# A change to a kernel

A Trainium2 kernel in Tile. Each change is traced through the code before it is run; then its result is given, and at the end why.

## The inputs

From the reference program:

~~~python
D_MODEL = 1024
BATCH = 1
SEQ = 512
DEPTH = 1
N_MEM = 256
HEAD_DIM = 64
NSA_HEADS = 8
NSA_KV_HEADS = 2
NSA_GROUP = NSA_HEADS // NSA_KV_HEADS
NSA_WIDTH = NSA_HEADS * HEAD_DIM
KV_WIDTH = NSA_KV_HEADS * HEAD_DIM
RWKV_HEADS = 8
RWKV_WIDTH = RWKV_HEADS * HEAD_DIM
MIX_WIDTH = NSA_WIDTH + RWKV_WIDTH
CMP_LEN = 32
CMP_STRIDE = 16
CMP_HIDDEN = 256
SEL_BLOCK = 64
SEL_TOP = 16
WINDOW = 512
Q_BLOCK = 128
DECAY_LORA = 64
AAA_LORA = 64
GATE_LORA = 128
N_BUCKETS = 32
MAX_DISTANCE = 2048
XATTN_HEADS = 4
XATTN_HEAD = D_MODEL // XATTN_HEADS
D_FF = -(-(8 * D_MODEL) // (3 * 256)) * 256
RMS_EPS = 1e-6
LNX_EPS = 64e-5
FORCE_SCORE = 1e4
NEG_SCORE = -1e9
NSA_SIZES = (NSA_WIDTH,) + (KV_WIDTH,) * 6 + (NSA_HEADS * 3,)
RWKV_SIZES = (RWKV_WIDTH,) * 3 + (DECAY_LORA, AAA_LORA, GATE_LORA)
NSA_COLS = sum(NSA_SIZES)
RWKV_COLS = sum(RWKV_SIZES)
IN_COLS = NSA_COLS + RWKV_COLS
kernel_name = 'hybrid_nsa_rwkv7_block'
~~~

The reference program's inputs, by name, type and shape:

~~~text
x: float32 [1, 512, 1024]
mem: float32 [1, 256, 1024]
rel_bias: float32 [32, 8]
norm_f_g: float32 [1024]
norm_mix_g: float32 [1, 1024]
w_in: float32 [1, 1024, 3096]
nsa_gate_b: float32 [1, 24]
cmp_pe_k: float32 [1, 32, 64]
cmp_pe_v: float32 [1, 32, 64]
cmp_k_w1: float32 [1, 2048, 256]
cmp_k_b1: float32 [1, 256]
cmp_k_w2: float32 [1, 256, 64]
cmp_v_w1: float32 [1, 2048, 256]
cmp_v_b1: float32 [1, 256]
cmp_v_w2: float32 [1, 256, 64]
rwkv_mu: float32 [1, 1792]
rwkv_w0: float32 [1, 512]
rwkv_w_up: float32 [1, 64, 512]
rwkv_a0: float32 [1, 512]
rwkv_a_up: float32 [1, 64, 512]
rwkv_g_up: float32 [1, 128, 512]
rwkv_k_k: float32 [1, 512]
rwkv_k_a: float32 [1, 512]
rwkv_r_k: float32 [1, 8, 64]
rwkv_lnx_w: float32 [1, 512]
rwkv_lnx_b: float32 [1, 512]
w_out: float32 [1, 1024, 1024]
norm_x_g: float32 [1, 1024]
norm_mem_g: float32 [1, 1024]
w_q_x: float32 [1, 1024, 1024]
w_kv_x: float32 [1, 1024, 2048]
w_o_x: float32 [1, 1024, 1024]
norm_ffn_g: float32 [1, 1024]
w_gate: float32 [1, 1024, 2816]
w_up: float32 [1, 1024, 2816]
w_down: float32 [1, 2816, 1024]
~~~

## The kernel

This version passes the check below. Parts that the changes do not touch are left out, as marked.

~~~python
import math
from contextlib import ExitStack
import numpy as np
import concourse.bass as bass
import concourse.tile as tile
from concourse import mybir
F32 = mybir.dt.float32
F32R = mybir.dt.float32r
AF = mybir.ActivationFunctionType
ALU = mybir.AluOpType
D = 1024
T = 512
NM = 256
DFF = 2816
NF = DFF // 128
KD = D // 128
RW0 = 1304
CW = -0.5 * math.exp(-0.5)
NQ, NT, NU = 26, 10, 4
C_ID, C_TRI, C_BONE, C_CEN, C_MASK, C_VAL = 0, 128, 256, 384, 512, 640
def _constants():
    p = np.arange(128)
    same = (p[:, None] // 64) == (p[None, :] // 64)
    ident = np.eye(128)
    tri = same & (p[:, None] <= p[None, :])
    bone = same * 1.0
    cen = ident - bone / 64.0
# ... lines 28 to 31 left out
    cst = np.concatenate([ident, tri, bone, cen, mask, val], axis=1).astype(np.float32)
# ... lines 33 to 38 left out
    live = dist >= 0
    oneh[bucket[live], np.arange(640)[live]] = 1.0
    oneh[32, ~live] = 1.0
    return cst, oneh
INV_LAG, CH_LAG, SC_LAG = 28.0, 0.7, 0.4
ADJ, MUL = {}, {}
class Threads:
    def __init__(self, mark, **pools):
        self.clock, self.q, self.ev, self.n, self.mark = 0.0, [], {}, 0, mark
        self.pools = pools
    def add(self, prio, name, gen, at=0.0):
        self.q.append([prio, self.n, max(at, self.clock), None, gen, name, 0])
        self.n += 1
    def done(self, ev, lag=0.0):
        self.ev[ev] = self.clock + lag
    def fits(self, t):
        return t[3] is None or (isinstance(t[3], dict) and all(self.pools[p.upper()] >= n for p, n in t[3].items()))
    def free(self, **kw):
        for p, n in kw.items():
            self.pools[p] += n
    def run(self):
        while self.q:
            for t in self.q:
                if isinstance(t[3], str) and t[3] in self.ev:
                    t[2], t[3] = max(t[2], self.ev[t[3]]) + ADJ.get(t[5].split()[0] + ":%d" % t[6], 0.0), None
            live = [t for t in self.q if self.fits(t)]
            assert live, (self.pools, [(t[5], t[6], t[3]) for t in self.q])
            ready = [t for t in live if t[2] <= self.clock]
            if not ready:
                self.clock = min(t[2] for t in live)
                continue
            t = min(ready, key=lambda t: (t[0], t[1]))
            if t[3]:
                for p, n in t[3].items():
                    if p in self.pools:
                        self.pools[p] -= n
                t[3] = None
            self.mark(t[5] + ":%d" % t[6])
            t[6] += 1
            try:
                y = next(t[4])
            except StopIteration:
                self.q.remove(t)
                continue
            if isinstance(y, (str, dict)):
                t[3] = y
            else:
                t[2] = self.clock + y * MUL.get(t[5].split()[0], 1.0) + ADJ.get(t[5].split()[0] + ":%d" % t[6], 0.0)
def _body(ctx, tc, I, out, dbg=None, upto=99, mark=lambda s: None):
    nc = tc.nc
    V, A, G, PE = nc.vector, nc.scalar, nc.gpsimd, nc.tensor
    ps1 = bass.MemoryType.PSUM
    cp = ctx.enter_context(tc.tile_pool(name="cp", bufs=1))
    pp = ctx.enter_context(tc.tile_pool(name="pp", bufs=1))
    qp = ctx.enter_context(tc.tile_pool(name="qp", bufs=1, space=ps1))
    dp = ctx.enter_context(tc.tile_pool(name="dp", bufs=1, space=bass.MemoryType.DRAM))
    cnt = [0]
    def nm(s):
        cnt[0] += 1
        return f"{s}_{cnt[0]}"
    def mk(tag, bufs):
        def f(shape=(128, 512), dt=F32, n=tag):
            return pp.tile(list(shape), dt, tag=tag, bufs=bufs, name=nm(n))
        return f
    def mkp(tag, bufs, w=512):
        def f(shape=None, n=tag):
            return qp.tile(list(shape or (128, w)), F32, tag=tag, bufs=bufs, name=nm(n))
        return f
# ... lines 107 to 116 left out
    tS = mk("st", 12)
    pA, pB, pC, pD, pS = mkp("A", 2), mkp("B", 2), mkp("C", 1), mkp("D", 1), mkp("S", 2)
    v32 = lambda t: t.bitcast(F32)
    th = Threads(mark, Q=NQ - 7, T=NT, U=NU, K=3, S=2)
    def small(shape, n):
        return cp.tile(list(shape), F32, tag=nm(n), name=nm(n))
    def after(ins, first):
        tc.add_manual_dep(ins.ins, first.ins.name,
                          mybir.DependencyInfo(mybir.DependencyClass.NoSync, mybir.DependencyReason.DATA), reason="order")
        return ins
    last = [None]
    def pin(ins, cost):
        if last[0] is not None:
            after(ins, last[0])
        last[0] = ins
        th.clock += cost
        return ins
    def now(ins):
        return after(ins, last[0]) if last[0] is not None else ins
    def free(ap):
        n = 1
        for d in ap.shape[1:]:
            n *= d
        return n
    def mm(o, l, r, start, stop):
        m, n = free(l), free(r)
        if l.dtype == F32R:
            c = (0.055 if m <= 64 else 0.107) if n <= 128 else n * 0.000422
        elif m <= 32:
            c = 0.04
        elif m <= 64:
            c = max(0.08, n * 0.0009 + 0.02)
        else:
            c = max(0.214, n * 0.00168)
        return pin(PE.matmul(o, lhsT=l, rhs=r, start=start, stop=stop, skip_group_check=True), c)
    def tr(o, i, idn):
        return pin(PE.transpose(o, i, idn), 0.109 if i.shape[0] > 64 else 0.056)
    def D_(name, ap):
        if dbg is not None and name in dbg:
            nc.sync.dma_start(dbg[name], ap)
    def bcast(src, n, off=0, parts=128):
        return bass.AP(tensor=src.tensor, offset=src.offset + off, ap=[[0, parts], [1, n]])
    mark("params")
    def gain(n):
        g = tQ([128, 1024], n="gain")
        return g, A.dma_start(g, bcast(I[n], 1024))
    xt = [tQ([128, 1024], n="x") for _ in range(4)]
    cst = small([128, 641], "cst")
    x_load = lambda i: nc.sync.dma_start(xt[i], I["x"][0, i * 128:(i + 1) * 128, :])
    x_load(0)
    gmix, _ = gain("norm_mix_g")
    x_load(1)
    A.dma_start(cst, I["cst"])
    x_load(2)
    x_load(3)
    ident, tri = cst[:, 0:128], cst[:, 128:256]
    bones, cen, mask2 = cst[:, 256:384], cst[:, 384:512], cst[:, 512:640]
    valid0 = cst[:, 640:641]
    rows = tT([70, 128], n="rows")
    plist = [("rwkv_mu", 14), ("rwkv_k_k", 4), ("rwkv_k_a", 4), ("rwkv_r_k", 4),
             ("rwkv_a0", 4), ("rwkv_lnx_w", 4), ("rwkv_lnx_b", 4),
             ("cmp_pe_k", 16), ("cmp_pe_v", 16)]
    off = {}
    r0 = 0
    for n, k in plist:
        off[n] = r0
        r0 += k
    pcol = small([128, 70], "pcol")
    col = lambda n, k: pcol[:, off[n] + k:off[n] + k + 1]
    omu, oka, ha0, kst = small([128, 14], "omu"), small([128, 4], "oka"), small([128, 4], "ha0"), small([128, 2], "kst")
    bones_r = cp.tile([128, 128], F32R, tag="bones_r", name="bones_r")
    G.memset(kst[:, 0:1], -0.5)
    G.memset(kst[:, 1:2], 64e-5)
    mhalf = kst[:, 0:1]
    def param_loads():
        for n, k in plist:
            a = I[n][0]
            if len(a.shape) == 2:
                a = a.rearrange("a b -> (a b)")
            nc.sync.dma_start(rows[off[n]:off[n] + k, :], a.rearrange("(k p) -> k p", p=128))
        nc.sync.dma_start(aup[64:128, :], I["rwkv_a_up"][0])
        nc.sync.dma_start(wup[0:64, :], I["rwkv_w_up"][0])
        nc.sync.dma_start(wup[64:65, :], I["rwkv_w0"])
        nc.sync.dma_start(gb, bcast(I["nsa_gate_b"], 24))
    def params():
        pt = pB(n="pt")
        tr(pt[:, :70], rows, ident[:70, :70])
        V.tensor_copy(pcol, pt[:, :70])
        V.tensor_scalar(omu, pcol[:, 0:14], -1.0, 1.0, op0=ALU.mult, op1=ALU.add)
        V.tensor_scalar(oka, pcol[:, off["rwkv_k_a"]:off["rwkv_k_a"] + 4], -1.0, 1.0, op0=ALU.mult, op1=ALU.add)
        V.tensor_scalar(ha0, pcol[:, off["rwkv_a0"]:off["rwkv_a0"] + 4], 0.5, None, op0=ALU.mult)
        V.tensor_copy(bones_r, bones)
    def rstd(x):
        sq, ss = [tT(n="sq") for _ in range(2)], tS([128, 2], n="ss")
        A.activation(sq[0], x[:, 0:512], AF.Square, accum_out=ss[:, 0:1])
        V.tensor_tensor_reduce(out=sq[1], in0=x[:, 512:1024], in1=x[:, 512:1024], scale=1.0, scalar=D * 1e-6,
                               op0=ALU.mult, op1=ALU.add, accum_out=ss[:, 1:2])
        V.tensor_scalar(ss[:, 0:1], ss[:, 0:1], ss[:, 1:2], 1.0 / D, op0=ALU.add, op1=ALU.mult)
        G.tensor_tensor(ss[:, 1:2], ss[:, 0:1], mhalf, op=ALU.pow)
        return ss[:, 1:2]
    def scaled(x, g, keep):
        r = rstd(x)
        ys = []
        for h in range(2):
            hs = slice(h * 512, h * 512 + 512)
            y = tT(n="xs") if keep else x[:, hs]
            if h == 0:
                V.scalar_tensor_tensor(y, x[:, hs], r, g[:, hs], op0=ALU.mult, op1=ALU.mult)
            else:
                A.activation(y, x[:, hs], AF.Copy, scale=r)
                G.tensor_tensor(y, y, g[:, hs], op=ALU.mult)
            ys.append(y)
        return ys
    def flip(ys, dst):
        for h in range(2):
            p = pB([128, 4, 128], n="tr")
            for k in range(4):
                tr(p[:, k], ys[h][:, k * 128:(k + 1) * 128], ident)
            for z, (H, L) in enumerate(dst(h)):
                n = H.shape[1]
                split(H, L, p[:, z * n:z * n + n])
            yield 0
    def norm_tile(x, g, dst, keep):
        ys = scaled(x, g, keep)
        th.free(T=2)
        yield 4.0
        yield from flip(ys, dst)
    def split(H, L, src, eng=None):
        A.copy(H, src)
        (eng or V).tensor_sub(L, src, v32(H))
    class Feat:
        def __init__(self, *HL):
            self.HL, self.per = HL, KD // len(HL)
        def h(self, k, sl=slice(None), z=0):
            return self.HL[k // self.per][z][:, k % self.per, sl]
        def l(self, k, sl=slice(None)):
            return self.h(k, sl, 1)
        def dst(self, i):
            sl = slice(i * 128, (i + 1) * 128)
            def f(h):
                if self.per == KD:
                    return [[x[:, h * 4:h * 4 + 4, sl] for x in self.HL[0]]]
                n = len(self.HL) // 2
                return [[x[:, :, sl] for x in p] for p in self.HL[h * n:h * n + n]]
            return f
    def qpair(n):
        t = tQ([128, 2, 512], F32R, n=n)
        return t[:, 0, :], t[:, 1, :]
    def wload(parts, kt, cols, dst=None, eng=None):
        w = tW([128, kt, cols], n="w")
        for sl, c0, s in parts:
            now(nc.sync.dma_start(w[sl, :, c0:c0 + s.shape[2]], s))
        def halves():
            h, l = dst or (tH([128, kt, cols], F32R, n="wh"), tL([128, kt, cols], F32R, n="wl"))
            split(h, l, w, eng)
            return h, l
        return halves
    ALLP = slice(0, 128)
    def wcols(name, c0, n, k0=0, k1=KD):
        return I[name][0].rearrange("(k p) c -> p k c", p=128)[:, k0:k1, c0:c0 + n]
    def proj(p, W, xn, sl=slice(0, T)):
        WH, WL = W
        for k in range(KD):
            mm(p[:, sl], WH[:, k, :], xn.h(k, sl), k == 0, False)
            mm(p[:, sl], WH[:, k, :], xn.l(k, sl), False, False)
            mm(p[:, sl], WL[:, k, :], xn.h(k, sl), False, k == KD - 1)
            yield 0
    def bulk(items, then):
        todo = [i for i in items if i[0]]
        raw, W = {}, {}
        def load(n):
            if n < len(todo):
                if len(todo[n]) > 2:
                    yield todo[n][2]
                raw[n] = todo[n][0]()
        def halves(n):
            if n < len(todo):
                W[n] = raw[n]()
        yield from load(0)
        then()
        yield from load(1)
        halves(0)
        n = 0
        for ld, run, *_ in items:
            if ld:
                halves(n + 1)
                yield from load(n + 2)
                yield from run(W[n])
                n += 1
            else:
                yield from run(None)
    def feat_item(parts, xn, fin, bank=None, need=None):
        def ld():
            return wload(parts, KD, 128)
        def run(W):
            p = (bank or pA)(n="pj")
            yield from proj(p, W, xn())
            if need:
                yield need
            fin(p)
        return ld, run
    def duo(xn, ev, one, two):
        def ld():
            a, b = wload(one[0], KD, 128), wload(two[0], KD, 128)
            return lambda: [a(), b()]
        def run(W):
            p = [one[1](n="pj"), two[1](n="pj")]
            for h in range(2):
                for i in range(2):
                    yield f"{ev}{2 * h + i}"
                for z in range(2):
                    yield from proj(p[z], W[z], xn(), slice(h * 256, h * 256 + 256))
            for z, x in enumerate((one, two)):
                if len(x) > 3:
                    yield x[3]
                x[2](p[z])
        return ld, run
    xn = Feat([tX([128, KD, T], F32R, n="xn") for _ in range(2)])
    xn1 = lambda: xn
    def start():
        ys = [scaled(xt[i], gmix, False) for i in range(4)]
        yield 6.0
        for i in range(4):
            yield from flip(ys[i], xn.dst(i))
            th.done(f"xn{i}", 1.5)
            yield 1.0
        th.free(Q=5)
        params()
    def mix(p, m, o):
        tmp = tT(n="tmp")
        G.memset(tmp[:, 0:1], 0.0)
        A.activation(tmp[:, 1:512], p[:, 0:511], AF.Copy, scale=col("rwkv_mu", m))
        V.scalar_tensor_tensor(o, p, omu[:, m:m + 1], tmp, op0=ALU.mult, op1=ALU.add)
    sgd = small([128, 512], "sgd")
    lw, ld_ = tQ([128, 2, 512], n="lw"), tQ([128, 2, 512], n="ld")
    aup, wup, wdad, thd = lw[:, 0], lw[0:65, 1], ld_[:, 0], ld_[0:65, 1]
    def lora_fin(p):
        mix(p, 12, wdad)
        G.memset(thd[64:65, :], 1.0)
        A.activation(thd[0:64, :], wdad[0:64, :], AF.Tanh)
        th.done("lora", 3.0)
    def gd_fin(p):
        mix(p, 13, sgd)
        A.activation(sgd, sgd, AF.Tanh, scale=0.5)
        G.tensor_scalar(sgd, sgd, 0.5, 0.5, op0=ALU.mult, op1=ALU.add)
    AR, AM, BKt, VT, rkv = {}, {}, {}, {}, {}
    oT = {}
    WC = small([128, 4, 8], "WC")
    def bsum(x, n, al):
        H, L = al(dt=F32R, n="bh"), al(dt=F32R, n="bl")
        split(H, L, x)
        yield 2.5
        p = pS(n=n)
        mm(p, bones_r, H, True, False)
        mm(p, bones_r, L, False, True)
        yield p
    def rkv_item(j, m):
        def fin(p):
            o = tT(n="rkv")
            mix(p, 4 * m + j, o)
            rkv[j, m] = o
            th.done(f"rkv{j}{m}", 2.0)
        return feat_item([(ALLP, 0, wcols("w_in", RW0 + 512 * m + j * 128, 128))], xn1, fin, need=dict(T=1))
    ndr = dp.tile([128, 32, 32], F32, name="ndr")
    ndv = ndr.rearrange("(h e j c) s t -> h e j s c t", h=2, e=2, j=4, c=8)
    bdr = dp.tile([4, 128, 512], F32, name="bdr")
    def rwkv_pair(j):
        c8 = lambda x: x.rearrange("p (c t) -> p c t", c=8)
        yield "lora"
        if j > 0:
            yield f"pt{j - 1}"
        yield dict(T=2, s=1)
        p = pS(n="z")
        for i in range(4):
            mm(p[:, i * 128:(i + 1) * 128], thd[:, i * 128:(i + 1) * 128], wup[:, j * 128:(j + 1) * 128], True, True)
        tw = tT(n="thw")
        A.activation(tw, p, AF.Tanh, scale=0.5)
        p = pS(n="za")
        mm(p, aup[64:128, j * 128:(j + 1) * 128], wdad[64:128, :], True, True)
        av = tT(n="a")
        A.activation(av, p, AF.Tanh, bias=ha0[:, j:j + 1], scale=0.5)
        G.tensor_scalar(tw, tw, 1.0, None, op0=ALU.add)
        G.tensor_scalar(av, av, 0.5, 0.5, op0=ALU.mult, op1=ALU.add)
        yield 4.0
        yield dict(s=1)
        p = pS(n="cum")
        for i in range(4):
            mm(p[:, i * 128:(i + 1) * 128], tw[:, i * 128:(i + 1) * 128], tri, True, True)
        wi = tI([128, 8, 65], n="winc")
        G.memset(wi[:, :, 0:1], 1.0)
        A.activation(wi[:, :, 1:65], c8(p), AF.Exp, scale=CW)
        winc, wexc = wi[:, :, 1:65], wi[:, :, 0:64]
        winv = c8(tw)
        A.activation(winv, c8(p), AF.Exp, scale=-CW)
        if j == 3:
            th.free(Q=2)
# ... lines 413 to 415 left out
        yield dict(U=3)
        sq = tU(n="sq")
        A.activation(sq, k_, AF.Square, scale=col("rwkv_k_k", j))
        bs = bsum(sq, "ss", tU)
        yield next(bs)
        yield dict(T=1, Q=2, s=1)
        p = next(bs)
        th.free(U=2)
        ri = sq
        V.tensor_scalar(ri, p, 1e-24, None, op0=ALU.max)
        A.activation(ri, ri, AF.Ln)
        A.activation(ri, ri, AF.Exp, scale=-0.5)
        kk = tT(n="kk")
        V.scalar_tensor_tensor(kk, k_, col("rwkv_k_k", j), ri, op0=ALU.mult, op1=ALU.mult)
        ar = tQ([128, 8, 128], n="AR")
        bk = tQ([128, 8, 2, 64], n="BK")
        V.scalar_tensor_tensor(ar[:, :, 0:64], c8(kk), -1.0, wexc, op0=ALU.mult, op1=ALU.mult)
        V.tensor_mul(kk, kk, av)
        V.tensor_mul(bk[:, :, 0, :], c8(kk), winv)
        km = av
        V.tensor_scalar(km, av, col("rwkv_k_a", j), oka[:, j:j + 1], op0=ALU.mult, op1=ALU.add)
        V.tensor_mul(km, km, k_)
        V.tensor_mul(bk[:, :, 1, :], c8(km), winv)
        th.free(T=2, U=1)
        th.done(f"pt{j}")
        yield f"rkv{j}0"
        r_ = rkv[j, 0]
        V.tensor_mul(ar[:, :, 64:128], c8(r_), winc)
        AR[j] = ar
        t = kk
        V.scalar_tensor_tensor(t, r_, col("rwkv_r_k", j), km, op0=ALU.mult, op1=ALU.mult)
        th.free(T=2)
        yield dict(U=2)
        bs = bsum(t, "bon", tU)
        yield next(bs) + 6.0
        yield f"rkv{j}2"
        yield dict(s=1)
        p = next(bs)
        th.free(U=2)
        v_ = rkv[j, 2]
        V.tensor_mul(t, p, v_)
        now(nc.sync.dma_start(bdr[j], t))
        th.free(T=1)
        yield dict(Q=2)
        am2 = []
        for e in range(2):
            am = tQ([128, 8, 128], n="AM")
            sl = slice(e * 64, e * 64 + 64)
            for hf in range(2):
                p = pB(n="sc")
                for c in range(4):
                    cc = hf * 4 + c
                    for o in range(2):
                        mm(p[o * 64:o * 64 + 64, c * 128:(c + 1) * 128], bk[sl, cc, o ^ e, :], ar[sl, cc, :], True, True)
                V.tensor_tensor(am[:, hf * 4:hf * 4 + 4, :], p.rearrange("p (c t) -> p c t", c=4),
                                mask2.rearrange("p (o t) -> p o t", o=1).broadcast_to([128, 4, 128]), op=ALU.mult)
# ... lines 472 to 478 left out
        yield dict(Q=1)
# ... lines 480 to 483 left out
        th.free(Q=1)
        yield 4.0
        yield dict(Q=1)
# ... lines 487 to 496 left out
        th.free(Q=1)
# ... lines 498 to 508 left out
        th.free(T=1)
# ... lines 510 to 512 left out
    def inverse():
        yield dict(Q=2, U=4)
# ... lines 515 to 525 left out
        ydr = dp.tile([128, 32, 32], F32, name="ydr")
        V.tensor_copy(nb[0:64], yb[0:64].rearrange("p s t -> p t s"))
        xdr = dp.tile([64, 32, 32], F32, name="xdr")
# ... lines 529 to 531 left out
        th.free(Q=2)
# ... lines 533 to 544 left out
        LT = {}
# ... lines 546 to 575 left out
    HEADS = [(j, e, e * 64) for j in range(4) for e in range(2)]
    def chain():
        yield "vt"
        def own(q):
            p = pS([128, 2, 4, 64], n="zv")
            for c in (2 * q, 2 * q + 1):
                for j, e, o in HEADS:
                    r = slice(64 - o, 128 - o)
                    mm(p[o:o + 64, c % 2, j, :], AM[j][e][r, c, 0:64], VT[c // 4][r, c % 4, j, :], True, True)
            z = tU([128, 2, 4, 64], n="zv")
            A.copy(z, p)
            return z
        yield dict(s=1)
# ... lines 589 to 591 left out
        S = None
        for c in range(8):
# ... lines 594 to 596 left out
            if c > 0:
                for j, e, o in HEADS:
                    mm(p[o:o + 64, 0, j, :], AR[j][o:o + 64, c, 0:64], S[o:o + 64, j, :], True, True)
                Z = t1([128, 4, 64], n="Z")
                V.tensor_add(Z, p[:, 0], zv[:, c % 2])
                yield CH_LAG
            else:
                Z = zv[:, 0]
# ... lines 605 to 628 left out
            S = Sn
            yield CH_LAG
        th.done("chain", 1.0)
        th.free(Q=16, U=4)
        yield dict(Q=1)
# ... lines 634 to 664 left out
        th.free(Q=3)
# ... lines 666 to 686 left out
    KK = []
    def k_item(br):
        def fin(p):
            if br == 0:
                KK.extend(tQ([128, 2, 512], F32R, n="K") for _ in range(2))
            split(KK[0][:, br, :], KK[1][:, br, :], p)
        return feat_item([(ALLP, 0, wcols("w_in", (768, 1024)[br], 128))], xn1, fin, need=None if br else dict(Q=2))
# ... lines 694 to 696 left out
    def vg_item(k0, k1):
        def ld():
            return wload([(ALLP, 0, wcols("w_in", 896, 128, k0, k1)), (ALLP, 128, wcols("w_in", 1152, 152, k0, k1))], k1 - k0, 280)
        def run(W):
            WH, WL = W
            if k0 == 0:
                yield dict(S=2)
                vacc.extend([pA(n="vg"), pA(n="vg"), pS(n="vg"), pS(n="vg")])
            for i in range(4):
                sl = slice(i * 128, i * 128 + 128)
                o = vacc[i][:, 0:280]
                for k in range(k0, k1):
                    mm(o, xn.h(k, sl), WH[:, k - k0, :], k == 0, False)
                    mm(o, xn.h(k, sl), WL[:, k - k0, :], False, False)
                    mm(o, xn.l(k, sl), WH[:, k - k0, :], False, k == KD - 1)
                    yield 0
            if k1 == KD:
                yield dict(Q=1)
                Vt.append(tQ([128, 4, 256], n="Vt"))
                for i in range(4):
                    A.copy(Vt[0][:, i, :], vacc[i][:, 0:256])
                    V.tensor_add(gates[:, i, :], vacc[i][:, 256:280], gb)
                g2 = gates.rearrange("p a b -> p (a b)")
                V.tensor_scalar(g2, g2, -80.0, None, op0=ALU.max)
                A.activation(g2, g2, AF.Exp, scale=-1.0)
                V.tensor_scalar(g2, g2, 1.0, None, op0=ALU.add)
                V.reciprocal(g2, g2)
                th.free(S=2)
        return ld, run
    qT = {}
    def q_item(jp):
        def fin(p):
            H, L = qpair("q")
            A.activation(H, p, AF.Copy, scale=0.125)
            V.scalar_tensor_tensor(L, p, 0.125, v32(H), op0=ALU.mult, op1=ALU.subtract)
            qT[jp] = (H, L)
            th.done(f"q{jp}", 2.0)
        return feat_item([(ALLP, 0, wcols("w_in", jp * 64, 64)), (ALLP, 64, wcols("w_in", 256 + jp * 64, 64))], xn1, fin, need=dict(Q=1))
# ... lines 735 to 737 left out
        def w1():
            w = (tH, tL)[q % 2]([128, 2, 2, 256], n="w1")
            for b, n in enumerate(("cmp_k_w1", "cmp_v_w1")):
                now(nc.sync.dma_start(w[:, b], I[n][0].rearrange("(k p) c -> p k c", p=128)[:, q * 2:q * 2 + 2, :]))
            return w
        def ld():
            return w1
        def run(w):
            if q == 0:
                yield "blk0"
                yield "blk1"
                cmph.append(pD(n="cmph"))
            for k in range(2):
                kt = q * 2 + k
                for b in range(2):
                    mm(cmph[0][b * 64:b * 64 + 64, 0:256], blks[b][:, kt].rearrange("p g c -> p (g c)"),
                       w[:, b, k, :], kt == 0, kt == 15)
                yield 0
            if q == 7:
                th.free(Q=2)
                th.add(1, "compress", compress(), th.clock)
        return ld, run
    def compress():
        yield dict(T=5)
# ... lines 762 to 771 left out
        V.tensor_scalar(u, u, 0.044715, 1.0, op0=ALU.mult, op1=ALU.add)
        V.tensor_mul(u, u, hb)
        V.tensor_scalar(u, u, -50.0, None, op0=ALU.max)
        A.activation(u, u, AF.Exp, scale=-2.0 * math.sqrt(2.0 / math.pi))
        V.tensor_scalar(u, u, 1.0, None, op0=ALU.add)
# ... lines 777 to 784 left out
        Kc.extend(cp.tile([128, 64], F32R, tag=f"Kc{z}", name=f"Kc{z}") for z in range(2))
# ... lines 786 to 799 left out
        th.free(T=5)
        th.done("Kc", 1.5)
    rb = small([33, 8], "rb")
    udr = dp.tile([8, 640], F32, name="udr")
    def bias():
        yield dict(Q=2)
# ... lines 806 to 816 left out
        th.free(Q=2)
    BT, PVb = {}, {}
    def bt_load(jp):
        b = tQ([128, 2, 512], n="Bt")
        for a in range(2):
            s = udr[4 * a + jp:4 * a + jp + 1, :]
            A.dma_start(b[:, a, :], bass.AP(tensor=s.tensor, offset=s.offset, ap=[[1, 128], [1, 512]]))
        BT[jp] = b
    def unit(u):
        jp, i = u // 4, u % 4
        yield dict(T=2 if i < 2 else 4, K=1)
# ... lines 828 to 831 left out
        KH, KL = KK
# ... lines 833 to 844 left out
        ST, SW = {}, {}
# ... lines 846 to 910 left out
        for brs in ([(0, 1)] if i < 2 else [(0,), (1,)]):
            PT = yield from scores_T(brs)
# ... lines 913 to 926 left out
        th.free(K=1)
# ... lines 928 to 935 left out
    def attention():
        yield "Kc"
        for u in range(16):
            if u % 4 == 0:
                yield f"q{u // 4}"
                if u == 0:
                    yield dict(Q=1)
                    bt_load(0)
                if u < 12:
                    yield dict(Q=1)
                    bt_load(u // 4 + 1)
            th.add(2, f"attention {u}", unit(u), th.clock)
            yield f"s{u}"
# ... lines 949 to 963 left out
    def kx_item(k):
        def ld():
            return wload([(ALLP, 0, wcols("w_kv_x", k * 128, 128))], KD, 128)
        def run(W):
            yield "mn"
            p = pA(n="kx")
            WH, WL = W
            o = p[:, 0:256]
            for d in range(KD):
                h, l = mn[0].h(d), mn[0].l(d)
                mm(o, WH[:, d, :], h, d == 0, False)
                mm(o, WH[:, d, :], l, False, False)
                mm(o, WL[:, d, :], h, False, d == KD - 1)
                yield 0
            kx[k] = (kxt[0][:, k, 0, :], kxt[0][:, k, 1, :])
            split(kx[k][0], kx[k][1], o)
# ... lines 980 to 982 left out
        def ld():
            return wload([(ALLP, 0, wcols("w_kv_x", 1024 + hf * 512, 512, q * 2, q * 2 + 2))], 2, 512)
        def run(W):
            yield "mn"
            h, w = W
            if q == 0:
                vxa[hf] = [pA(n="vx") for _ in range(2)]
            for k2 in range(2):
                k = q * 2 + k2
                for i in range(2):
                    sl = slice(i * 128, i * 128 + 128)
                    xh, xl = mn[0].h(k, sl), mn[0].l(k, sl)
                    o = vxa[hf][i]
                    mm(o, xh, h[:, k2], k == 0, False)
                    mm(o, xh, w[:, k2], False, False)
                    mm(o, xl, h[:, k2], False, k == KD - 1)
                yield 0
            if q == 3:
                yield dict(Q=2)
                for i in range(2):
                    vx[i, hf] = qpair("vx")
                    split(*vx[i, hf], vxa[hf][i])
# ... lines 1005 to 1009 left out
        def ld():
            if q < 2:
                parts = [(slice(a * 64, a * 64 + 64), 0,
                          wv[a * 256 + q * 128:a * 256 + q * 128 + 128, cs].rearrange("(k d) c -> d k c", d=64)) for a in range(2)]
            else:
                parts = [(ALLP, 0, wcols("w_out", hf * 512, 512, q * 2, q * 2 + 2))]
            return wload(parts, 2, 512)
        def run(W):
            h, w = W
            if hf == 0:
                for k2 in range(2):
                    yield f"o{q * 2 + k2}"
            if q == 0:
                if hf == 1:
                    yield dict(S=2)
                acc[hf] = [b(n="acc") for b in ((pA, pA, pC, pB) if hf == 0 else (pS, pS, pD, pB))]
            for k2 in range(2):
                k = q * 2 + k2
                for i in range(4):
                    sl = slice(i * 128, i * 128 + 128)
                    o = acc[hf][i]
                    mm(o, oT[k][0][:, sl], h[:, k2], k == 0, False)
                    mm(o, oT[k][0][:, sl], w[:, k2], False, False)
                    mm(o, oT[k][1][:, sl], h[:, k2], False, k == KD - 1)
                    yield 0
            if q == 3:
                for i in range(4):
                    V.tensor_add(xr[i][:, cs], acc[hf][i], xr[i][:, cs])
                    if hf == 1:
                        D_(f"x1_{i}", xr[i])
                if hf == 1:
                    th.free(Q=8, S=2)
                    for i in range(4):
                        th.done(f"x1_{i}", 0.8 * (i + 1))
        return ld, run
    def xr_load(dep):
        for i in range(4):
            xr.append(tQ([128, 1024], n="xr"))
            after(nc.sync.dma_start(xr[i], I["x"][0, i * 128:(i + 1) * 128, :]), dep)
    def norm_all(name, f, g, ev, done):
        name.append(f)
        for i in range(4):
            def one(i=i):
                yield f"{ev}_{i}"
                yield dict(T=4)
                yield from norm_tile(xr[i], g, f.dst(i), True)
                th.free(T=2)
                th.done(f"{done}{i}", 1.5)
            th.add(1, "norm", one(), th.clock)
        th.free(Q=0)
    xn2, xq, ox = [], {}, {}
    def xq_fin(k):
        def fin(p):
            H, L = xq[k] = qpair("xq")
            A.activation(H, p, AF.Copy, scale=1.0 / 16)
            V.scalar_tensor_tensor(L, p, 1.0 / 16, v32(H), op0=ALU.mult, op1=ALU.subtract)
            if k == 1:
                th.free(Q=1)
            if k == 7:
                th.free(Q=8)
            if k % 2 == 1:
                th.add(1, "xatt", xhead(k // 2), th.clock + 2.0)
        return fin
    def xq_part(k):
        return [(ALLP, 0, wcols("w_q_x", k * 128, 128))]
    def xhead(hx):
        P4 = []
        yield dict(T=2)
# ... lines 1078 to 1098 left out
        th.free(Q=2)
        yield 2.5
        yield dict(T=4)
        PT = []
        for m in range(2):
# ... lines 1104 to 1106 left out
            H, L = tT(dt=F32R, n="xpH"), tT(dt=F32R, n="xpL")
            split(H, L, pt)
            PT.append((H, L))
        th.free(T=2)
# ... lines 1111 to 1132 left out
    def wo_item(hf, q):
        cs = slice(hf * 512, hf * 512 + 512)
        def ld():
            if hf == 1:
                dst = tuple(tQ([128, 2, 512], F32R, n="wo") for _ in range(2))
                wo1.append(dst)
            return wload([(ALLP, 0, wcols("w_o_x", hf * 512, 512, q * 2, q * 2 + 2))], 2, 512, dst if hf else None)
        def run(W):
            h, w = W
            if hf == 1 and q < 3:
                return
            if q == 0:
                acc[2] = [pA(n="acc"), pA(n="acc"), pC(n="acc"), pD(n="acc")]
            if hf == 0:
                for k2 in range(2):
                    k = q * 2 + k2
                    yield f"ox{k}"
                    for i in range(4):
                        sl = slice(i * 128, i * 128 + 128)
                        o = acc[2][i]
                        mm(o, ox[k][0][:, sl], h[:, k2], k == 0, False)
                        mm(o, ox[k][0][:, sl], w[:, k2], False, False)
                        mm(o, ox[k][1][:, sl], h[:, k2], False, k == KD - 1)
                        yield 0
                if q == 3:
                    for i in range(4):
                        V.tensor_add(xr[i][:, cs], acc[2][i], xr[i][:, cs])
                return
            for i in range(4):
                sl = slice(i * 128, i * 128 + 128)
                o = (pS if i % 2 else pB)(n="acc")
                for k in range(KD):
                    wh, wl = wo1[k // 2][0][:, k % 2], wo1[k // 2][1][:, k % 2]
                    mm(o, ox[k][0][:, sl], wh, k == 0, False)
                    mm(o, ox[k][0][:, sl], wl, False, False)
                    mm(o, ox[k][1][:, sl], wh, False, k == KD - 1)
                    yield 0
                V.tensor_add(xr[i][:, cs], o, xr[i][:, cs])
                D_(f"x2_{i}", xr[i])
                th.done(f"x2_{i}", 0.8)
            th.free(Q=16)
        return (ld, run, dict(Q=2)) if hf else (ld, run)
    xn3, hid = [], {}
    pgs = {}
    def ffn_part(f, up):
        return [(ALLP, 0, wcols("w_up" if up else "w_gate", f * 128, 128))]
    def gate_fin(f):
        return lambda p: pgs.__setitem__(f, p)
    def up_fin(f):
        def fin(p):
            pg = pgs[f]
            t = tT(n="th")
            A.activation(t, pg, AF.Tanh, scale=0.5)
            V.scalar_tensor_tensor(t, t, 1.0, pg, op0=ALU.add, op1=ALU.mult)
            V.scalar_tensor_tensor(t, t, 0.5, p, op0=ALU.mult, op1=ALU.mult)
            hid[f] = qpair("hid")
            split(*hid[f], t)
            th.done(f"hid{f}", 5.0)
            if f == 0:
                th.free(Q=1)
        return fin
    NR = 4
    wdr, gf = [], []
    def down_item(k):
        def ld():
            src = I["w_down"][0, k * 128:k * 128 + 128, :].rearrange("p (o c) -> p o c", o=1)
            dst = None
            if k >= NF - NR:
                if not wdr:
                    wdr.extend(tX([128, NR, 1024], F32R, n="wdr") for _ in range(2))
                z = k - NF + NR
                dst = (wdr[0][:, z:z + 1], wdr[1][:, z:z + 1])
            return wload([(ALLP, 0, src)], 1, 1024, dst)
        def step(o, k, i, hf, h, w):
            sl, cs = slice(i * 128, i * 128 + 128), slice(hf * 512, hf * 512 + 512)
            mm(o, hid[k][0][:, sl], h[:, cs], k == 0, False)
            mm(o, hid[k][0][:, sl], w[:, cs], False, False)
            mm(o, hid[k][1][:, sl], h[:, cs], False, k == NF - 1)
        def run(W):
            h, w = W
            if k == 0:
                acc[3] = [pA(n="acc"), pA(n="acc"), pB(n="acc"), pB(n="acc"), pS(n="acc"), pS(n="acc"), pC(n="acc"), pD(n="acc")]
                yield "hid20"
            if k < NF - NR:
                for i in range(4):
                    for hf in range(2):
                        step(acc[3][2 * i + hf], k, i, hf, h[:, 0], w[:, 0])
                        yield 0
                th.free(Q=1)
            elif k == NF - 1:
                yield "hid21"
                for i in range(4):
                    for hf in range(2):
                        for z in range(NR):
                            step(acc[3][2 * i + hf], NF - NR + z, i, hf, wdr[0][:, z], wdr[1][:, z])
                            yield 0
                        cs = slice(hf * 512, hf * 512 + 512)
                        V.tensor_add(xr[i][:, cs], acc[3][2 * i + hf], xr[i][:, cs])
                    r = rstd(xr[i])
                    for hf in range(2):
                        cs = slice(hf * 512, hf * 512 + 512)
                        V.scalar_tensor_tensor(xr[i][:, cs], xr[i][:, cs], r, gf[0][:, cs], op0=ALU.mult, op1=ALU.mult)
                        nc.sync.dma_start(out[0, i * 128:i * 128 + 128, cs], xr[i][:, cs])
        return ld, run
    def call(f, need=None):
        def run(W):
            if need:
                yield need
            f()
        return None, run
    def wait(ev):
        def run(W):
            yield ev
        return None, run
    def spawn_pair(j):
        return call(lambda: th.add(1, f"pair {j}", rwkv_pair(j), th.clock))
    dep = {}
    def note(n):
        return call(lambda: dep.__setitem__(n, last[0]))
    items = [duo(xn1, "xn", ([(ALLP, 0, wcols("w_in", RW0 + 1536, 128))], pA, lora_fin),
                 ([(ALLP, 0, wcols("w_in", RW0 + 1664, 128))], pA, gd_fin))]
    for j in (0, 1):
        items += [spawn_pair(j)] + [rkv_item(j, m) for m in (1, 0, 2)]
        if j == 0:
            items += [call(lambda: th.add(1, "bias", bias(), th.clock))]
    items += [cv_item(0), cv_item(1)]
    nq = 0
    for j in (2, 3):
        items += [spawn_pair(j)]
        for m in (1, 0, 2):
            items += [rkv_item(j, m), cmp_item(nq)]
            nq += 1
    items += [k_item(0), cmp_item(6), k_item(1), cmp_item(7)]
    items += [vg_item(0, 3), vg_item(3, 6), vg_item(6, 8)] + [q_item(jp) for jp in range(4)]
    items += [call(lambda: th.add(4, "mem", mem_load(last[0]), th.clock))]
    items += [kx_item(k) for k in range(8)] + [wait("chain")] + [vx_item(0, q) for q in range(4)]
    items += [call(lambda: xr_load(last[0]), dict(Q=4))]
    items += [wout_item(hf, q) for hf in range(2) for q in range(4)]
    def x_norm():
        g, i = gain("norm_x_g")
        after(i, last[0])
        f = Feat(*[[tQ([128, 2, T], F32R, n="xn") for _ in range(2)] for _ in range(4)])
        norm_all(xn2, f, g, "x1", "xn2")
    items += [call(x_norm, dict(Q=9))] + [vx_item(1, q) for q in range(4)]
    items += [duo(lambda: xn2[0], "xn2", (xq_part(0), pA, xq_fin(0), dict(Q=1)), (xq_part(1), pA, xq_fin(1), dict(Q=1)))] + \
        [feat_item(xq_part(k), lambda: xn2[0], xq_fin(k), need=dict(Q=1)) for k in range(2, 8)] + [wo_item(0, q) for q in range(4)] + [wo_item(1, q) for q in range(4)]
    def f_norm():
        g, i = gain("norm_ffn_g")
        after(i, last[0])
        f = Feat([tX([128, KD, T], F32R, n="xn") for _ in range(2)])
        norm_all(xn3, f, g, "x2", "xn3")
    k = len(items) - 1
    items.insert(k, call(f_norm, dict(Q=1)))
    def gf_load():
        g, i = gain("norm_f_g")
        after(i, last[0])
        gf.append(g)
    fx = lambda: xn3[0]
    items += [duo(fx, "xn3", (ffn_part(0, 0), pA, gate_fin(0)), (ffn_part(0, 1), pC, up_fin(0), dict(Q=1)))]
    for f in range(1, NF):
        items += [feat_item(ffn_part(f, 0), fx, gate_fin(f)), feat_item(ffn_part(f, 1), fx, up_fin(f), (pC, pD)[f % 2], dict(Q=1))]
    items += [down_item(k) for k in range(2)] + [call(gf_load, dict(Q=1))] + [down_item(k) for k in range(2, NF)]
    th.add(0, "start", start())
    th.add(3, "bulk", bulk(items, param_loads))
    th.add(2, "att", attention())
    th.run()
_INS = ['x', 'mem', 'rel_bias', 'norm_f_g', 'norm_mix_g', 'w_in', 'nsa_gate_b', 'cmp_pe_k', 'cmp_pe_v',
        'cmp_k_w1', 'cmp_k_b1', 'cmp_k_w2', 'cmp_v_w1', 'cmp_v_b1', 'cmp_v_w2',
        'rwkv_mu', 'rwkv_w0', 'rwkv_w_up', 'rwkv_a0', 'rwkv_a_up', 'rwkv_g_up',
        'rwkv_k_k', 'rwkv_k_a', 'rwkv_r_k', 'rwkv_lnx_w', 'rwkv_lnx_b', 'w_out',
        'norm_x_g', 'norm_mem_g', 'w_q_x', 'w_kv_x', 'w_o_x',
        'norm_ffn_g', 'w_gate', 'w_up', 'w_down']
def kernel(**inputs):
    import concourse.bacc as _bacc
    from concourse.bass_utils import run_bass_kernel_spmd as _run
    nc = _bacc.Bacc("TRN2", target_bir_lowering=False, num_devices=1)
    cst, oneh = _constants()
    given = {n: np.ascontiguousarray(inputs[n]) for n in _INS}
    given["cst"], given["oneh"] = cst, oneh
    arrays, args = {}, {}
    for name, a in given.items():
        arrays[f"in_{name}_dram"] = a
        args[name] = nc.dram_tensor(f"in_{name}_dram", a.shape, mybir.dt.from_np(a.dtype), kind="ExternalInput").ap()
    out = nc.dram_tensor("out_0_dram", (1, T, D), F32, kind="ExternalOutput").ap()
# ... lines 1317 to 1322 left out
~~~

## The check

Each version is built for the chip and then run in the instruction-level simulator with its race detector on. The run must end, and the outputs must be finite and agree with the reference within bounds. A version can fail by a data race, a semaphore race, a deadlock, NaN or inf, wrong values, a read of memory that it has not written, or a refusal by the build. The simulator fills memory that was never written with NaN and refuses most reads of bytes that still belong to an earlier tile. Tile gives a tile its slot at its first write; tiles of one tag take their slots in the order in which the code first writes them, while other ready work may be reordered; a deadlock over slots is found when the kernel is built.

## Change 1, to the kernel above

~~~diff
--- before.py
+++ after.py
@@ -157,21 +157,13 @@
     def bcast(src, n, off=0, parts=128):
         return bass.AP(tensor=src.tensor, offset=src.offset + off, ap=[[0, parts], [1, n]])
     mark("params")
-    def gain(n):
+    def gain(n, eng=A):
         g = tQ([128, 1024], n="gain")
-        return g, A.dma_start(g, bcast(I[n], 1024))
+        return g, eng.dma_start(g, bcast(I[n], 1024))
     xt = [tQ([128, 1024], n="x") for _ in range(4)]
-    cst = small([128, 641], "cst")
-    x_load = lambda i: nc.sync.dma_start(xt[i], I["x"][0, i * 128:(i + 1) * 128, :])
-    x_load(0)
-    gmix, _ = gain("norm_mix_g")
-    x_load(1)
-    A.dma_start(cst, I["cst"])
-    x_load(2)
-    x_load(3)
-    ident, tri = cst[:, 0:128], cst[:, 128:256]
-    bones, cen, mask2 = cst[:, 256:384], cst[:, 384:512], cst[:, 512:640]
-    valid0 = cst[:, 640:641]
+    ident, cst = small([128, 128], "ident"), small([128, 513], "cst")
+    tri, bones, cen, mask2 = (cst[:, i * 128:i * 128 + 128] for i in range(4))
+    valid0 = cst[:, 512:513]
     rows = tT([70, 128], n="rows")
     plist = [("rwkv_mu", 14), ("rwkv_k_k", 4), ("rwkv_k_a", 4), ("rwkv_r_k", 4),
              ("rwkv_a0", 4), ("rwkv_lnx_w", 4), ("rwkv_lnx_b", 4),
@@ -188,7 +180,10 @@
     G.memset(kst[:, 0:1], -0.5)
     G.memset(kst[:, 1:2], 64e-5)
     mhalf = kst[:, 0:1]
+    def x_load(i):
+        nc.sync.dma_start(xt[i], I["x"][0, i * 128:(i + 1) * 128, :])
     def param_loads():
+        nc.sync.dma_start(cst, I["cst"][:, 128:641])
         for n, k in plist:
             a = I[n][0]
             if len(a.shape) == 2:
@@ -208,42 +203,52 @@
         V.tensor_copy(bones_r, bones)
     def rstd(x):
         sq, ss = [tT(n="sq") for _ in range(2)], tS([128, 2], n="ss")
-        A.activation(sq[0], x[:, 0:512], AF.Square, accum_out=ss[:, 0:1])
-        V.tensor_tensor_reduce(out=sq[1], in0=x[:, 512:1024], in1=x[:, 512:1024], scale=1.0, scalar=D * 1e-6,
-                               op0=ALU.mult, op1=ALU.add, accum_out=ss[:, 1:2])
-        V.tensor_scalar(ss[:, 0:1], ss[:, 0:1], ss[:, 1:2], 1.0 / D, op0=ALU.add, op1=ALU.mult)
+        seq(A, A.activation(sq[0], x[:, 0:512], AF.Square, accum_out=ss[:, 0:1]))
+        seq(V, V.tensor_tensor_reduce(out=sq[1], in0=x[:, 512:1024], in1=x[:, 512:1024], scale=1.0, scalar=D * 1e-6,
+                                      op0=ALU.mult, op1=ALU.add, accum_out=ss[:, 1:2]))
+        seq(V, V.tensor_scalar(ss[:, 0:1], ss[:, 0:1], ss[:, 1:2], 1.0 / D, op0=ALU.add, op1=ALU.mult))
         G.tensor_tensor(ss[:, 1:2], ss[:, 0:1], mhalf, op=ALU.pow)
         return ss[:, 1:2]
-    def scaled(x, g, keep):
-        r = rstd(x)
+    def scaled(x, g, keep, r=None):
+        r = r or rstd(x)
         ys = []
         for h in range(2):
             hs = slice(h * 512, h * 512 + 512)
             y = tT(n="xs") if keep else x[:, hs]
             if h == 0:
-                V.scalar_tensor_tensor(y, x[:, hs], r, g[:, hs], op0=ALU.mult, op1=ALU.mult)
+                seq(V, V.scalar_tensor_tensor(y, x[:, hs], r, g[:, hs], op0=ALU.mult, op1=ALU.mult))
             else:
-                A.activation(y, x[:, hs], AF.Copy, scale=r)
+                seq(A, A.activation(y, x[:, hs], AF.Copy, scale=r))
                 G.tensor_tensor(y, y, g[:, hs], op=ALU.mult)
             ys.append(y)
         return ys
+    def flip_half(ys, dst, h):
+        p = pB([128, 4, 128], n="tr")
+        for k in range(4):
+            tr(p[:, k], ys[h][:, k * 128:(k + 1) * 128], ident)
+        for z, (H, L) in enumerate(dst(h)):
+            n = H.shape[1]
+            split(H, L, p[:, z * n:z * n + n])
     def flip(ys, dst):
         for h in range(2):
-            p = pB([128, 4, 128], n="tr")
-            for k in range(4):
-                tr(p[:, k], ys[h][:, k * 128:(k + 1) * 128], ident)
-            for z, (H, L) in enumerate(dst(h)):
-                n = H.shape[1]
-                split(H, L, p[:, z * n:z * n + n])
+            flip_half(ys, dst, h)
             yield 0
     def norm_tile(x, g, dst, keep):
         ys = scaled(x, g, keep)
         th.free(T=2)
         yield 4.0
         yield from flip(ys, dst)
+    order = {}
+    def seq(e, ins):
+        if order.get("on"):
+            if e in order:
+                after(ins, order[e])
+            order[e] = ins
     def split(H, L, src, eng=None):
-        A.copy(H, src)
-        (eng or V).tensor_sub(L, src, v32(H))
+        seq(A, A.copy(H, src))
+        i = (eng or V).tensor_sub(L, src, v32(H))
+        if not eng:
+            seq(V, i)
     class Feat:
         def __init__(self, *HL):
             self.HL, self.per = HL, KD // len(HL)
@@ -262,11 +267,11 @@
     def qpair(n):
         t = tQ([128, 2, 512], F32R, n=n)
         return t[:, 0, :], t[:, 1, :]
-    def wload(parts, kt, cols, dst=None, eng=None):
+    def wload(parts, kt, cols, dst=None):
         w = tW([128, kt, cols], n="w")
         for sl, c0, s in parts:
             now(nc.sync.dma_start(w[sl, :, c0:c0 + s.shape[2]], s))
-        def halves():
+        def halves(eng=None):
             h, l = dst or (tH([128, kt, cols], F32R, n="wh"), tL([128, kt, cols], F32R, n="wl"))
             split(h, l, w, eng)
             return h, l
@@ -281,7 +286,7 @@
             mm(p[:, sl], WH[:, k, :], xn.l(k, sl), False, False)
             mm(p[:, sl], WL[:, k, :], xn.h(k, sl), False, k == KD - 1)
             yield 0
-    def bulk(items, then):
+    def bulk(items, first):
         todo = [i for i in items if i[0]]
         raw, W = {}, {}
         def load(n):
@@ -292,10 +297,9 @@
         def halves(n):
             if n < len(todo):
                 W[n] = raw[n]()
-        yield from load(0)
-        then()
+        W[0] = first
+        yield "xn0"
         yield from load(1)
-        halves(0)
         n = 0
         for ld, run, *_ in items:
             if ld:
@@ -333,14 +337,53 @@
         return ld, run
     xn = Feat([tX([128, KD, T], F32R, n="xn") for _ in range(2)])
     xn1 = lambda: xn
+    W0 = []
     def start():
-        ys = [scaled(xt[i], gmix, False) for i in range(4)]
+        order["on"] = True
+        x_load(0)
+        gmix, _ = gain("norm_mix_g", nc.sync)
+        nc.sync.dma_start(ident, I["cst"][:, 0:128])
+        x_load(1)
+        w = [wload(x, KD, 128) for x in W0]
+        W0.clear()
+        x_load(2)
+        x_load(3)
+        param_loads()
+        r, ys = {}, {}
+        def norm(i):
+            ys[i] = scaled(xt[i], gmix, False, r[i])
+        turn = lambda i, h: flip_half(ys[i], xn.dst(i), h)
+        r[0] = rstd(xt[0])
+        norm(0)
+        r[1] = rstd(xt[1])
         yield 6.0
-        for i in range(4):
-            yield from flip(ys[i], xn.dst(i))
-            th.done(f"xn{i}", 1.5)
-            yield 1.0
+        turn(0, 0)
+        norm(1)
+        yield 1.0
+        turn(0, 1)
+        yield 1.0
+        turn(1, 0)
+        W0.append(w[0]())
+        turn(1, 1)
+        W0.append(w[1](G))
+        th.done("xn0", 1.5)
+        th.done("xn1", 1.5)
+        r[2] = rstd(xt[2])
+        norm(2)
+        r[3] = rstd(xt[3])
+        yield 3.0
+        turn(2, 0)
+        norm(3)
+        yield 0.5
+        turn(2, 1)
+        th.done("xn2", 1.0)
+        yield 1.0
+        turn(3, 0)
+        turn(3, 1)
+        th.done("xn3", 1.0)
         th.free(Q=5)
+        order.clear()
+        yield 0
         params()
     def mix(p, m, o):
         tmp = tT(n="tmp")
@@ -1292,8 +1335,9 @@
     for f in range(1, NF):
         items += [feat_item(ffn_part(f, 0), fx, gate_fin(f)), feat_item(ffn_part(f, 1), fx, up_fin(f), (pC, pD)[f % 2], dict(Q=1))]
     items += [down_item(k) for k in range(2)] + [call(gf_load, dict(Q=1))] + [down_item(k) for k in range(2, NF)]
+    W0.extend([(ALLP, 0, wcols("w_in", RW0 + c, 128))] for c in (1536, 1664))
     th.add(0, "start", start())
-    th.add(3, "bulk", bulk(items, param_loads))
+    th.add(3, "bulk", bulk(items, W0))
     th.add(2, "att", attention())
     th.run()
 _INS = ['x', 'mem', 'rel_bias', 'norm_f_g', 'norm_mix_g', 'w_in', 'nsa_gate_b', 'cmp_pe_k', 'cmp_pe_v',
~~~

### Trace

**Step 1. Hunks in order.**
- `gain` takes an engine. `cst` [128,641] becomes `ident` [128,128] plus `cst` [128,513]. The early x, gain and cst DMAs go.
- `x_load` becomes a def, and `param_loads` also loads `cst`.
- `rstd`, `scaled` and `split` wrap ScalarE and VectorE work in `seq`. `scaled` takes `r`. `flip_half` is split out of `flip`.
- `seq`/`order`: NoSync edges along program order, per engine, while `order["on"]` is set.
- `wload`: `eng` moves to `halves`.
- `bulk`: item 0's load and halves go. `W[0] = first`, then `yield "xn0"`.
- `start`: issues the loads, interleaves norms and transposes, splits both item 0 weights, and clears `order` before `params()`.
- Tail: `W0` holds the two weight specs. Tags touched: Q, T, st, W, H, L, B banks.

**Step 2. Constants.** `I["cst"][:, 128:641]` is 513 columns. Old tri 128:256 maps to new 0:128, bones to 128:256, cen to 256:384, mask2 to 384:512, valid0 to 512:513. `ident` is written by `nc.sync.dma_start(ident, ...)` ahead of the first `tr`. The bytes are unchanged: 512 + 2052 = 2564. This closes.

**Step 3. Names at run time.** Is `W0` filled before `run(W[0])`? `start` has priority 0, reads both specs, clears the list, then appends `w[0]()` and `w[1](G)`, and only then calls `th.done("xn0", 1.5)`. `bulk` holds the same list object and yields "xn0" first. `aup`, `wup`, `lw` exist before `th.run()`. `halves(eng=None)` suits the printed call `raw[n]()`. Whether an unprinted call still gives `wload` an `eng` is not visible.

**Step 4. Q and T tags.** Q: four x, gain, lw, ld make 7, matching `Q=NQ - 7`; `th.free(Q=5)` returns x and gain. T: rows is now written before the sq tiles; 1 + 4·2 = 9 against NT = 10. Both close.

**Step 5. `xn` and params order.** Tokens 0 to 255 are emitted by `turn(0,*)` and `turn(1,*)` before xn0 and xn1 are done. Tokens 256 to 511 come from `turn(2,*)` and `turn(3,*)` before xn2 and xn3 are done. `params()` follows `yield 0` at priority 0 with the same clock, so it is emitted before `lora_fin`. No read precedes its write.

**Step 6. GpSimd split.** `w[1](G)` runs `G.tensor_sub(L, w, v32(H))`, all in SBUF, so the rule that GpSimd cannot touch PSUM is met. All three operands are ordinary tiles with tracked dependencies.

**Step 7. B banks.** Each `flip_half` takes one [128,4,128] fp32 tile, one 2 KiB bank, two slots. The third transpose waits for the first split, which stands earlier in both `seq` chains. No cycle here.

**Step 8. What else enters the chain while `order` is on?** Call the clock at `th.done("xn0", 1.5)` c. `rstd` and `norm` are not pinned, so c does not move, and `yield 3.0` resumes `start` at c+3.0. `bulk` resumes at c+1.5, hence first. It runs `load(1)` (the rkv item has two fields, so nothing is yielded), then in the loop `halves(n + 1)` = `halves(1)`. That calls `split(h, l, w, eng)` with `eng` None, so `seq(A, A.copy(H, src))` and `seq(V, i)` append item 1's weight split to the chains. Only later does `start` emit `turn(2, 0)`, whose copy and subtract get edges behind item 1's.

**Step 9. Can item 1's split always proceed before `turn(2,0)`?** It needs a third H slot and a third L slot: `W0` already holds two of each. Those two are read by `duo`, both in `proj(p[z], W[z], xn(), slice(h * 256, ...))` with h = 0 and with h = 1. The h = 1 pass reads tokens 256 to 511, so the first pair is released only after `turn(2,*)` and `turn(3,*)` have written `xn`. With two slots in H or L there is a cycle: item 1's copy waits for a slot, the slot waits for duo's second half, that half waits for `turn(2,0)`'s split, and that split is ordered after item 1's copy.

**Step 10. How many slots have H and L?** Lines 107 to 116 are left out, so the number is bounded by space. The Trainium skill's SBUF page gives about 208 KiB usable per partition, 212,992 bytes. Q: 26·4096 = 106,496. T: 10·2048 = 20,480. U: 4·2048 = 8,192, taking the pool counters as the buffer counts. X: two live [128,8,512] tiles, 32,768. Sum 177,936, leaving 35,056. W needs 2·4096 for the duo. Three H and three L would add 24,576, leaving 35,056 − 8,192 − 24,576 = 2,288. But `cst` with `ident` is 2,564, `sgd` 2,048 and a `winc` tile 2,080, with Z tiles of 1,024 besides. Three of both does not fit. At least one tag therefore has two slots, and one is enough, since both the copy and the subtract are chained.

**Step 11. Did the earlier order avoid it?** Before, item 1's split carried no order edge against the transposes' splits. It could be scheduled after duo finished, while the `xn` splits went on, so two slots sufficed. The new `seq` edges remove that freedom. `order.clear()` comes only after `turn(3, 1)`, too late for an edge already recorded.

**Step 12. Later uses.** The xn2 and FFN duos run with `order` empty, so their splits stay unchained. `norm_tile` passes no `r` and keeps its earlier path.

**Step 13. Weighing.** Constants, names, PSUM banks, T and Q slots all close. One fault remains: item 1's weight split is inserted into the `seq` chains ahead of the transposes that must finish before its slot is freed. The slot count is inferred from the space sum rather than printed, which leaves doubt. The expected failure is a deadlock over the H or L slots, found when the kernel is built.

Verdict before the run: it deadlocks (chance of passing: 35 in 100).

### Result

The version deadlocked.

~~~text
DeadlockException: Deadlock detected!
Tile winc_126_619 (needed by I-620, InstMemset from kernel.py::449) is waiting for a slot of tag 'WI' of pool 'pp' (bufs=1); all of that tag's slots are held by winc_87_421.
Tile wh_60_194 (needed by I-196, InstTensorCopy from kernel.py::248) is waiting for a slot of tag 'WH' of pool 'pp' (bufs=2); all of that tag's slots are held by wh_48_160, wh_51_171.
If the tiles on a line above must be live at the same time, raise bufs= for their tag or give some of them another tag.
  line 1361, in kernel: with tile.TileContext(nc) as tc:
~~~

## Trying a fix

Steps 8 to 10 found this. On the message's second line, `wh_60_194` is item 1's copy, and `wh_48_160` and `wh_51_171`, the two `W0` halves, fill tag 'WH' (bufs=2). The `winc_126_619` line likely follows from it. Weight splits made by `bulk` must stay out of `order`.

~~~diff
--- before.py
+++ after.py
@@ -297,5 +297,7 @@
         def halves(n):
             if n < len(todo):
+                on = order.pop("on", False)
                 W[n] = raw[n]()
+                order["on"] = on
         W[0] = first
         yield "xn0"
~~~

Item 1's split gets no edge and becomes no predecessor, so in the `seq` chains `turn(2, 0)` follows only what `start` emitted; duo can finish and free both 'WH' slots. Before the change the same split also waited without such an edge. After `order.clear()` the restored value is False, so chaining stays off. No tile is added. What remains is a fault that the deadlock hid, in the new load order or the later values, since no version with this start has yet run. Chance of passing: 84 in 100.

The patched version passed the check.

The run confirms that the third weight split's place in the `seq` chains was the fault: with only that split's edges in the two chains gone, both waits disappear and the check passes; the patched version was not run on a chip. The patch cures the fault. It gives up only the order of that split against `start`'s work, and keeps the chaining inside `start`. Another place to mend is `start`, which could drop the flag before `yield 3.0` and set it again after.

## Why change 1 failed

The rule is that an order edge must not place a slot's waiter before work that the slot's holders still need; it follows from the code and the message's bufs=2. Before the change, the next item's weight split had no order edge against the splits that fill `xn`, so it could wait for its slot while they went on. The 'WI' wait went away with the same patch, so it was a consequence: the pair's work waits on lora output that the blocked duo could not deliver.

On a chip. The build stops while the instructions are being ordered, so no program exists and nothing reaches a chip.

The trace in hindsight. The trace's verdict was right, and steps 8 and 9 decided it. Step 10 rested on left-out lines and on pool counters taken as buffer counts, and its sum is false. 106,496 + 20,480 + 8,192 + 32,768 is 167,936, not 177,936, so 45,056 bytes are left, and 12,288 after W and three each of H and L. The tiles it then names, with one Z tile, take 7,716, so its "Three of both does not fit" is not shown. The two slots it concluded are borne out only by the message, which prints bufs=2 for 'WH'. Step 7's "No cycle here" is true of the B slots of which it speaks; the cycle runs through the 'WH' slots. Step 3's doubt about unprinted calls giving `wload` an `eng` stopped neither the failing version, which failed elsewhere, nor the patched version. Step 11's account of the earlier freedom agrees with the code.

To carry over. When a global flag adds order edges inside a coroutine that yields, list which other threads emit through the same helper before the flag drops, and check whether any of them waits for a slot whose holder needs work ordered later in the chain.
